# A change to a kernel

A Trainium2 kernel in raw Bass. Each change is traced through the code before it is run; then its result is given, and at the end why.

## The inputs

From the reference program:

~~~python
D_MODEL = 1024
BATCH = 1
SEQ = 256
DEPTH = 2
CHUNK = 64
EPS = 1e-6
HG_HEADS = 4
HG_DK = 128
HG_DV = 128
HG_WIDTH = HG_HEADS * HG_DV
SW_HEADS = 8
KV_HEADS = 2
GROUP = SW_HEADS // KV_HEADS
HEAD_DIM = 64
SW_WIDTH = SW_HEADS * HEAD_DIM
KV_WIDTH = KV_HEADS * HEAD_DIM
WINDOW = 128
W_CHUNKS = WINDOW // CHUNK
IN_WIDTH = 4 * HG_WIDTH + SW_WIDTH + 2 * KV_WIDTH + 2 * D_MODEL
D_FF = 3584
N_EXPERTS = 8
TOP_K = 2
N_DENSE = (DEPTH + 1) // 2
N_MOE = DEPTH // 2
PLE_DIM = 256
kernel_name = "hybrid_hgrn2_swa_moe_trunk"
_drawn_inputs = setup_inputs
def setup_inputs(seed: int = 0) -> dict:
    key = jax.random.key(seed)
    ks = jax.random.split(key, 24)
    f32 = jnp.float32
    def nrm(k, shape, fan_in):
        return jax.random.normal(k, shape, f32) * fan_in ** -0.5
    def gain(k, shape):
        return 1.0 + 0.02 * jax.random.normal(k, shape, f32)
    return {
        "x": jax.random.normal(ks[0], (BATCH, SEQ, D_MODEL), f32),
        "p": jax.random.normal(ks[1], (DEPTH, BATCH, SEQ, PLE_DIM), f32),
        "lb_logits": jax.random.normal(ks[2], (DEPTH, HG_WIDTH), f32),
        "g_mix": gain(ks[3], (DEPTH, D_MODEL)),
        "w_in": nrm(ks[4], (DEPTH, D_MODEL, IN_WIDTH), D_MODEL),
        "q_norm": gain(ks[5], (DEPTH, HEAD_DIM)),
        "k_norm": gain(ks[6], (DEPTH, HEAD_DIM)),
        "sinks": 0.5 * jax.random.normal(ks[7], (DEPTH, SW_HEADS), f32),
        "hgrn_norm": gain(ks[8], (DEPTH, HG_WIDTH)),
        "w_pa": nrm(ks[9], (DEPTH, HG_WIDTH, D_MODEL), HG_WIDTH),
        "w_pb": nrm(ks[10], (DEPTH, SW_WIDTH, D_MODEL), SW_WIDTH),
        "w_o": nrm(ks[11], (DEPTH, D_MODEL, D_MODEL), D_MODEL),
        "g_ffn": gain(ks[12], (DEPTH, D_MODEL)),
        "w_dense_gate": nrm(ks[13], (N_DENSE, D_MODEL, D_FF), D_MODEL),
        "w_dense_up": nrm(ks[14], (N_DENSE, D_MODEL, D_FF), D_MODEL),
        "w_dense_down": nrm(ks[15], (N_DENSE, D_FF, D_MODEL), D_FF),
        "w_router": nrm(ks[16], (N_MOE, D_MODEL, N_EXPERTS), D_MODEL),
        "w_moe_gate": nrm(ks[17], (N_MOE, N_EXPERTS, D_MODEL, D_FF), D_MODEL),
        "w_moe_up": nrm(ks[18], (N_MOE, N_EXPERTS, D_MODEL, D_FF), D_MODEL),
        "w_moe_down": nrm(ks[19], (N_MOE, N_EXPERTS, D_FF, D_MODEL), D_FF),
        "g_ple": gain(ks[20], (DEPTH, D_MODEL)),
        "w_ple_gate": nrm(ks[21], (DEPTH, D_MODEL, D_MODEL), D_MODEL),
        "w_ple_up": nrm(ks[22], (DEPTH, PLE_DIM, D_MODEL), PLE_DIM),
    }
def setup_inputs(seed=0):
    import zlib
    import numpy as np
    out = dict(_drawn_inputs(seed))
    spreads = {}
    factors = {'q_norm': 6.389, 'k_norm': 3.697, 'sinks': 8.0, 'g_ple': 8.0}
    for name, (base, spread) in spreads.items():
        noise = np.random.default_rng([zlib.crc32(name.encode()), seed]).standard_normal(out[name].shape)
        drawn = base * np.exp(spread * noise) if base else spread * noise
        out[name] = __import__('jax').numpy.asarray(drawn.astype(out[name].dtype))
    for name, factor in factors.items():
        out[name] = (out[name] * factor).astype(out[name].dtype)
    return out
~~~

## The kernel

This version passes the check below. Parts that the changes do not touch are left out, as marked.

~~~python
from contextlib import ExitStack
import concourse.bass as bass
from concourse import mybir
ALU = mybir.AluOpType
ACT = mybir.ActivationFunctionType
F32 = mybir.dt.float32
F32R = mybir.dt.float32r
I32 = mybir.dt.int32
U8 = mybir.dt.uint8
AX_X = mybir.AxisListType.X
P = 128
BANK = 512
# ... lines 13 to 17 left out
KV_HEADS = 2
HEAD_DIM = 64
# ... lines 20 to 25 stand in the diff
F_LEAST = 1e-19
def build_trunk(nc, x_in, p_in, lb_logits, g_mix, w_in, q_norm, k_norm, sinks, hgrn_norm, w_pa, w_pb, w_o,
                g_ffn, w_dense_gate, w_dense_up, w_dense_down, w_router, w_moe_gate, w_moe_up, w_moe_down,
                g_ple, w_ple_gate, w_ple_up, out):
    _, SEQ, D = x_in.shape
    DEPTH = p_in.shape[0]
    PLE = p_in.shape[3]
    IN = w_in.shape[2]
    D_FF = w_dense_gate.shape[2]
    EXPERTS = w_moe_gate.shape[1]
    TILES = SEQ // P
    KD = D // P
    HW = HEADS * P
# ... lines 39 to 48 stand in the diff
    F, Q, G, QA, KVA, I, GATES = range(7)
    IN_COLUMNS = [(HW, BANK), (0, BANK), (3 * HW, BANK), (4 * HW, BANK), (4 * HW + SW, 2 * KV), (2 * HW, BANK)]
# ... lines 51 to 53 left out
    PER_STEP = 2 * KD * BANK // UNIT + BANK // P * D // UNIT
    G_UNITS = KD * BANK // UNIT
    D_UNITS = BANK // P * D // UNIT
    PER_ITEM = STEPS * PER_STEP
# ... lines 58 to 60 left out
        for c0, width in IN_COLUMNS:
# ... lines 62 to 93 left out
    MOE = UP1 + 1
# ... lines 95 to 99 left out
    FIRST_ENDS = [(0, 3), (1, 2)]
# ... lines 101 to 110 left out
    def item_up(s):
        return item_gate(s) + G_UNITS
    def item_down(s):
        return item_up(s + 1) + G_UNITS if s + 1 < STEPS else PER_ITEM - D_UNITS
    with ExitStack() as ctx:
        def sb(name, shape, dt=F32):
            return ctx.enter_context(nc.sbuf_tensor(name, shape, dt))
        def sem(name):
            return ctx.enter_context(nc.semaphore(name))
        raw = sb("raw", [P, RAW_SLOTS, UNIT])
        w_hi = sb("w_hi", [P, SLOTS, UNIT], F32R)
        w_lo = sb("w_lo", [P, SLOTS, UNIT], F32R)
        x = sb("x", [P, TILES, D])
        normed = sb("normed", [P, TILES, D])
        hT = [sb("hT_hi", [P, KD, SEQ], F32R), sb("hT_lo", [P, KD, SEQ], F32R)]
        inner = [sb("inner_hi", [P, 4 * SEQ], F32R), sb("inner_lo", [P, 4 * SEQ], F32R)]
        innerT = [a[:, :].rearrange("p (k t) -> p k t", k=4) for a in inner]
# ... lines 128 to 133 left out
        x_slots = wide[:, 1024:2048]
        gain_rows = wide[:, 2048:3072]
        y_rows = wide[:, 3072:4096]
# ... lines 137 to 141 left out
        spread = [innerT[0][:, t, P:2 * P] for t in range(TILES)]
        last_y = [[a[:, 4 * half:4 * half + 4, P:2 * P] for half in range(2)] for a in hT]
# ... lines 144 to 159 left out
        pick = qk_mem[:, 0:256].rearrange("p (t s) -> p t s", t=TILES)
        p_tok = sb("p_tok", [P, TILES, PLE])
        ident = sb("ident", [P, P])
        later = sb("later", [P, P])
        ones = sb("ones", [P, P])
        column = sb("column", [P, P])
# ... lines 166 to 171 left out
        before = sb("before", [P, EXPERTS, EXPERTS])
# ... lines 173 to 201 left out
        pair_a, pair_b = pairs_mem[:, 0], pairs_mem[:, 1]
        rank = sb("rank", [P, TILES, EXPERTS])
        chosen = sb("chosen", [P, TILES, EXPERTS])
        gate_w = sb("gate_w", [P, TILES, EXPERTS])
# ... lines 206 to 220 stand in the diff
        sum_token = sb("sum_token", [P, 1], I32)
        pad_row = sb("pad_row", [P, 1])
# ... lines 223 to 226 left out
        n_items = sb("n_items", [P, 1])
        n_items_i = sb("n_items_i", [P, 2], I32)
        ps = ctx.enter_context(nc.psum_tensor("ps", [P, 8, BANK], F32))
        x_rows = nc.dram_tensor("x_rows", [SEQ + P, D], F32)
        x_sum = nc.dram_tensor("x_sum", [SEQ + P, D], F32)
        slot_rows = nc.dram_tensor("slot_rows", [P * ITEMS, 2], F32)
        GATE, UP, TRA, TRB = 4, 5, 6, 7
        def banks(b, n=1):
            return ps[:, b:b + n, :].rearrange("p b n -> p (b n)")
# ... lines 236 to 244 left out
        raw_filled = [sem(f"raw{s}_filled") for s in range(RAW_SLOTS)]
# ... lines 246 to 248 left out
        high_ready = sem("high_ready")
        low_ready = sem("low_ready")
        units_used = sem("units_used")
# ... lines 252 to 282 left out
        slots_loaded = sem("slots_loaded")
# ... lines 284 to 343 left out
        gatheredT_ready = sem("gatheredT_ready")
        spread_ready = sem("spread_ready")
        slot_next_ready = sem("slot_next_ready")
        item_silu = sem("item_silu")
# ... lines 348 to 350 left out
        item_actT = sem("item_actT")
        item_y_done = sem("item_y_done")
# ... lines 353 to 358 stand in the diff
        item_combined = sem("item_combined")
# ... lines 360 to 377 left out
        def _(sp):
            def load_unit(n, source, items=0):
                if n >= RAW_SLOTS:
                    sp.wait_ge(low_ready, n - RAW_SLOTS + 1 + items * PER_ITEM)
# ... lines 382 to 384 left out
            for k in range(UNIT // BANK):
                cols = slice(k * SEQ, (k + 1) * SEQ)
# ... lines 387 to 424 left out
            for piece, (t, half) in enumerate(PIECES):
                cols = slice(half * BANK, (half + 1) * BANK)
# ... lines 427 to 430 left out
        def _(pool):
            steps = [0]
            def link(ins):
                steps[0] += 1
                ins.then_inc(pool_step, 1)
                pool.wait_ge(pool_step, steps[0])
# ... lines 437 to 456 left out
            def fetch_slots():
# ... lines 458 to 461 left out
                pool.dma_start(x_rows[SEQ:SEQ + P, :], normed[:, 0, :]).then_inc(rows_stored, 16)
                pool.wait_ge(rows_stored, 32)
                pool.wait_ge(sums_stored, 32)
# ... lines 465 to 468 left out
                for t in range(TILES):
                    for n in range(TOP_K):
                        pool.wait_ge(spare_written, TOP_K * t + n + 1)
                        nc.gpsimd.tensor_tensor(pool_spare[:, :], minus_half[:, 0:1], minus_half[:, 0:1],
                                                ALU.add).then_inc(spare_written, 1)
                        nc.gpsimd.indirect_dma_start(out=slot_rows[:, :], out_offset=bass.IndirectOffsetOnAxis(codes[:, t, n:n + 1], 0),
                                                     in_=entries[:, t, n, :], in_offset=None).then_inc(slot_rows_stored, 16)
                pool.wait_ge(slot_rows_stored, 16 + 16 * TILES * TOP_K)
                pool.wait_ge(spare_written, TILES * TOP_K + 1)
                nc.gpsimd.tensor_tensor(pool_spare[:, :], minus_half[:, 0:1], minus_half[:, 0:1], ALU.add).then_inc(spare_written, 1)
                pool.dma_start(slots[:, :, :], slot_rows[:, :].rearrange("(s i) c -> s i c", i=ITEMS)).then_inc(slot_rows_loaded, 16)
# ... lines 480 to 482 left out
                with pool.Fori(0, count) as t:
                    pool.wait_ge(item_y_ready, t * 2 + 2)
                    pool.wait_ge(sums_stored, t * 16 + 32)
                    pool.wait_ge(sum_token_ready, t + 1)
# ... lines 487 to 500 stand in the diff
                pool.dma_start(x[:, :, :], x_sum[0:SEQ, :].rearrange("(t p) d -> p t d", p=P)).then_inc(x_summed, 16)
            for layer in range(DEPTH):
# ... lines 503 to 506 left out
                if layer == 0:
                    pool.wait_ge(pads_written, 1)
                    pool.dma_start(slot_rows[:, :].rearrange("(s i) c -> s i c", i=ITEMS), slots[:, :, :]).then_inc(slot_rows_stored, 16)
                if layer:
                    pool.wait_ge(merged_transposed, 4 * DEPTH)
                    pool.dma_start(gain_rows, g_ffn[layer:layer + 1, :].to_broadcast([P, D])).then_inc(gains_loaded, 16)
                    nc.gpsimd.memset(y_rows, 0.0).then_inc(item_y_ready, 2)
# ... lines 514 to 518 left out
        def _(act_e):
            split = [0]
            def keep_up(used, items=0, end=None):
                while split[0] < (used + SLOTS if end is None else min(used + SLOTS, end)):
                    n = split[0]
                    act_e.wait_ge(raw_filled[n % RAW_SLOTS], 16 * (n // RAW_SLOTS + 1) + items * (16 * PER_ITEM // RAW_SLOTS))
                    if n >= SLOTS:
                        act_e.wait_ge(units_used, n - SLOTS + 1 + items * PER_ITEM)
                    nc.scalar.activation(w_hi[:, n % SLOTS, :], raw[:, n % RAW_SLOTS, :], ACT.Copy).then_inc(high_ready, 1)
                    split[0] += 1
# ... lines 529 to 659 left out
            def dense():
                act_e.wait_ge(rstd_ready, 2)
                for s in range(STEPS):
# ... lines 663 to 666 left out
                    if s < STEPS - 1:
                        keep_up(DENSE0 + (item_down(s - 1) + D_UNITS - 1 if s else item_up(s) + G_UNITS))
                        for t in range(TILES):
                            act_e.wait_ge(act_transposed, TILES * s + t + 1)
                            nc.scalar.activation(innerT[0][:, :, t * P:(t + 1) * P], banks(6 + t).rearrange("p (k t) -> p k t", k=4),
                                                 ACT.Copy).then_inc(actT_high, 1)
                for part in range(2):
                    keep_up(DENSE0 + item_down(STEPS - 2) + part)
                    act_e.wait_ge(act_transposed, TILES * STEPS)
                    act_e.wait_ge(units_used, DENSE0 + item_down(STEPS - 2) + part + 1)
                    if part:
                        act_e.wait_ge(actT_ready, TILES * (STEPS - 1) + part)
                    nc.scalar.activation(last_act(innerT[0], part), last_act_ps(part), ACT.Copy).then_inc(actT_high, 1)
                keep_up(PLE0 - 1)
            def take_ple_up(t):
                if t == 0:
                    act_e.wait_ge(ple_up_tile0, 1)
                else:
                    act_e.wait_ge(units_used, UP1 + 1)
                nc.scalar.activation(ple_up[:, t, :], banks(2 * t, 2), ACT.Copy).then_inc(ple_up_taken, 1)
            def experts():
# ... lines 688 to 693 left out
                for t in range(TILES):
                    nc.scalar.activation(gate_w[:, t, :], gate_w[:, t, :], ACT.Exp, scale=rstd[:, t:t + 1]).then_inc(route_exps, 1)
# ... lines 696 to 740 stand in the diff
                        if half == 0:
                            act_e.wait_ge(sums_stored, t * 16 + 48)
# ... lines 743 to 749 stand in the diff
                    item(t)
                split[0] -= PER_ITEM
# ... lines 752 to 754 left out
            def embedding(layer, items=0):
# ... lines 756 to 762 left out
                if layer == 0:
                    act_e.wait_ge(units_used, base + GATE_UNITS)
# ... lines 765 to 768 left out
                else:
                    for piece, (t, half) in enumerate(PIECES):
                        if piece < 3:
                            act_e.wait_ge(out_pieces, 3 * PLE1_OUT + piece + 1)
                        else:
                            act_e.wait_ge(units_used, base + GATE_UNITS + items * PER_ITEM)
# ... lines 775 to 780 left out
            def first_high_part(part):
# ... lines 782 to 786 left out
                cols = slice(k * BANK, (k + count) * BANK)
# ... lines 788 to 823 left out
        def _(dve):
            steps = [0]
            def link(ins):
                steps[0] += 1
                ins.then_inc(vector_step, 1)
                dve.wait_ge(vector_step, steps[0])
            split = [0]
            def keep_up(used, items=0, end=None):
                while split[0] < (used + SLOTS if end is None else min(used + SLOTS, end)):
                    n = split[0]
                    dve.wait_ge(high_ready, n + 1 + items * PER_ITEM)
                    nc.vector.tensor_tensor(w_lo[:, n % SLOTS, :], raw[:, n % RAW_SLOTS, :],
                                            w_hi[:, n % SLOTS, :].bitcast(F32), ALU.subtract).then_inc(low_ready, 1)
                    split[0] += 1
            def low(part, full, cols):
                return nc.vector.tensor_tensor(part[1][cols], full, part[0][cols].bitcast(F32), ALU.subtract)
# ... lines 840 to 994 left out
            def mixer(layer):
# ... lines 996 to 1050 left out
                for t in range(TILES):
                    for h in range(HEADS):
                        cols = slice(h * P, (h + 1) * P)
# ... lines 1054 to 1136 left out
            def route():
                e2 = [P, TILES, EXPERTS, EXPERTS]
                dve.wait_ge(logits_done, 1)
                nc.vector.tensor_copy(logit_parts, banks(GATE)[0:2 * EXPERTS, 0:SEQ]).then_inc(logits_copied, 1)
# ... lines 1141 to 1150 left out
                nc.vector.tensor_scalar(chosen[:, :, :], rank[:, :, :], TOP_K - 0.5, None, ALU.is_lt).then_inc(chosen_ready, 1)
# ... lines 1152 to 1154 left out
                count_ps = banks(TRA)[:, TILES * EXPERTS:(TILES + 1) * EXPERTS]
                link(nc.vector.scalar_tensor_tensor(place[:, :, :], place_ps, 1.0, chosen[:, :, :], ALU.add, ALU.mult))
                for t in range(TILES):
                    last = nc.vector.tensor_scalar(pick[:, t, :], column[:, :], 1.0, place[:, t, 0:1], ALU.add, ALU.is_equal)
                last.then_inc(picks_ready, 1)
# ... lines 1160 to 1167 stand in the diff
                dve.wait_ge(route_exps, TILES)
                link(nc.vector.tensor_tensor(gate_w[:, :, :], gate_w[:, :, :], chosen[:, :, :], ALU.mult))
                link(nc.vector.reduce_sum(top[:, :], gate_w[:, :, :], AX_X))
                link(nc.vector.reciprocal(top[:, :], top[:, :]))
                link(nc.vector.tensor_tensor(gate_w[:, :, :], gate_w[:, :, :],
                                             top[:, :].unsqueeze(2).to_broadcast([P, TILES, EXPERTS]), ALU.mult))
# ... lines 1174 to 1180 stand in the diff
                shift = pair_a[:, 1, 0, :]
# ... lines 1182 to 1192 stand in the diff
                nc.vector.tensor_scalar(codes[:, :, 0], code_max[:, :], -1.0, None, ALU.add)
                nc.vector.scalar_tensor_tensor(codes[:, :, 1], code_sum[:, :], -1.0, code_max[:, :], ALU.add,
                                               ALU.subtract).then_inc(codes_ready, 1)
            def place_gates():
                link(nc.vector.tensor_tensor(first_gate, gate_w[:, :, :], first_code, ALU.mult))
                nc.vector.reduce_sum(entries[:, :, 0, 1], first_gate, AX_X)
# ... lines 1199 to 1215 stand in the diff
                nc.vector.tensor_copy(slot_now[:, 0:1], banks(TRB)[:, 0:1])
                nc.vector.tensor_scalar(slot_now[:, 1:2], table, float(SEQ), None, ALU.add)
                nc.vector.tensor_scalar(slot_now[:, 2:3], table, float(SEQ - P), None, ALU.add)
                link(nc.vector.tensor_scalar(pad_now[:, :], table, 0.0, pad_row[:, 0:1], ALU.is_equal, ALU.mult))
                link(nc.vector.scalar_tensor_tensor(slot_token[:, :], table, float(SEQ), pad_now[:, :], ALU.add, ALU.add))
            def experts():
# ... lines 1222 to 1224 left out
                keep_up(UP1)
                keep_up(MOE - 1)
# ... lines 1227 to 1234 stand in the diff
                            first_slots()
                        keep_up(MOE + item_gate(s) + G_UNITS, t)
                        if s:
                            actT_low_part(s - 1)
# ... lines 1239 to 1248 stand in the diff
                            place_gates()
                        if first and s == 3:
                            extras()
                        if s == 4:
                            dve.wait_ge(slot_rows_loaded, 16)
                            dve.wait_ge(sums_stored, t * 16 + 48)
                            nc.vector.tensor_copy(sum_token[:, :], slot_token[:, :]).then_inc(sum_token_ready, 1)
                            dve.wait_ge(sum_token_ready, t + 2)
                            token = slots[:, bass.ds(t + 1, 1), 0]
                            nc.vector.tensor_copy(slot_token[:, :], token).then_inc(tokens_ready, 1)
                            nc.vector.tensor_copy(slot_next[:, 0:1], slots[:, bass.ds(t + 1, 1), 1])
                            nc.vector.tensor_copy(slot_next[:, 1:2], token)
                            nc.vector.tensor_scalar(slot_next[:, 2:3], token, -float(P), None,
                                                    ALU.add).then_inc(slot_next_ready, 1)
# ... lines 1263 to 1269 stand in the diff
                        for tile in range(TILES):
                            spot = nc.vector.tensor_scalar(spread[tile], column[:, :], slot_now[:, tile + 1:tile + 2], None,
# ... lines 1272 to 1274 left out
                    dve.wait_ge(slot_next_ready, t + 1)
                    dve.wait_ge(item_act, t * STEPS + STEPS)
# ... lines 1277 to 1284 stand in the diff
                dve.wait_ge(counted, 1)
                last_item = dve.value_load(n_items_i[0:1, 1:2], min_val=EXPERTS - 1, max_val=EXPERTS + EXTRA - 1)
# ... lines 1287 to 1289 left out
                split[0] -= PER_ITEM
                item(last_item, last=True)
# ... lines 1292 to 1299 stand in the diff
                    xv = x[:, tile, half * BANK:(half + 1) * BANK]
                    nc.vector.tensor_tensor(xv, xv, banks(2 * tile + half), ALU.add).then_inc(item_added, 1)
# ... lines 1302 to 1311 left out
            def split_p(layer):
                dve.wait_ge(pT_high, layer + 1)
                low(inner, banks(P_BANK[layer]), (slice(None), slice(0, PLE * TILES))).then_inc(pT_ready, 1)
            def embedding(layer, items=0):
# ... lines 1316 to 1326 left out
                for piece, (t, half) in enumerate(PIECES):
                    cols = slice(half * BANK, (half + 1) * BANK)
# ... lines 1329 to 1341 left out
            def first_low_part(part):
# ... lines 1343 to 1347 left out
                cols = slice(k * BANK, (k + count) * BANK)
# ... lines 1349 to 1378 left out
        def _(pe):
            def products(o, x_parts, x_cols, n, width, k, cols, first, last, items=0):
                parts = [a[:, n % SLOTS, :].rearrange("p (k n) -> p k n", n=width)[:, k, cols] for a in (w_hi, w_lo)]
                if (n, k) in FIRST_COUNT:
                    pe.wait_ge(first_low, FIRST_COUNT[n, k])
                elif k == 0 or (n, k) in FIRST_ENDS:
                    pe.wait_ge(low_ready, n + 1 + items * PER_ITEM)
# ... lines 1386 to 1391 stand in the diff
                nc.tensor.matmul(o, x_parts[0][x_cols], parts[1], start=False, stop=False)
                return nc.tensor.matmul(o, x_parts[1][x_cols], parts[0], start=False, stop=last)
            def mm(o, lhsT, rhs, start, stop):
                return nc.tensor.matmul(o, lhsT, rhs, start=start, stop=stop)
# ... lines 1396 to 1420 left out
            def columns(k, t):
                return (slice(None), k, slice(t * P, (t + 1) * P))
# ... lines 1423 to 1464 left out
            def first_products(k):
                whole = (0, k) in FIRST_ENDS
                outs = [banks(COLUMN_BANK[F] + t) for t in range(TILES)]
                high, low = (a[:, 0, k * BANK:(k + 1) * BANK] for a in (w_hi, w_lo))
# ... lines 1469 to 1537 left out
            def attention_scores(layer, a):
                for h in range(4):
                    for queries in CHUNKS if a else [slice(0, P)]:
                        for v in range(KV_HEADS):
                            group = slice(v * HEAD_DIM, (v + 1) * HEAD_DIM)
                            tokens = slice(a * P + queries.start, a * P + queries.stop)
# ... lines 1544 to 1740 left out
                last.then_inc(places_done, 1)
            def gather_first():
# ... lines 1743 to 1749 stand in the diff
            def slot_table():
                for n in range(TILES):
                    for own in CHUNKS:
                        last = mm(banks(TRB)[own, 0:2], pick[:, n, own], slot_columns[:, n, :], n == 0, n == TILES - 1)
# ... lines 1754 to 1760 stand in the diff
                flip_half(x, NORM_BANK[2], half, x_transposed)
            def experts():
# ... lines 1763 to 1772 left out
                def item(t, is_last=False):
                    def step_product(first_unit, bank, first=False):
                        for k in range(KD):
                            if first and k % 4 == 0:
                                pe.wait_ge(gatheredT_ready, t * 2 + k // 4 + 1)
                            last = products(banks(bank), hT, columns(k, 0), MOE + first_unit + k // 4, BANK, k % 4,
                                            slice(0, BANK), k == 0, k == KD - 1, t)
                            if k % 4 == 3:
                                last.then_inc(units_used, 1)
# ... lines 1782 to 1792 stand in the diff
                            pe.wait_ge(item_silu, t * STEPS + s)
                        step_product(item_gate(s), GATE, s == 0)
# ... lines 1795 to 1800 left out
                        if s:
                            pe.wait_ge(item_actT, t * STEPS + s)
                            for k in range(4):
                                for half in range(2):
                                    last = down_tile(s - 1, k, half)
                                if k % 2:
                                    last.then_inc(units_used, 1)
                                if s == STEPS - 1 and k == 1:
                                    flip(s)
# ... lines 1810 to 1826 stand in the diff
                            spread_piece(tile, 1)
# ... lines 1828 to 1834 stand in the diff
                    for k in range(2):
                        for half in range(2):
                            last = down_tile(STEPS - 1, k, half)
                    last.then_inc(units_used, 1)
                    for half in range(2):
# ... lines 1840 to 1843 left out
                        else:
                            last.then_inc(units_used, 1)
# ... lines 1846 to 1897 left out
~~~

## The check

Each version is built for the chip and then run in the instruction-level simulator with its race detector on. The run must end, and the outputs must be finite and agree with the reference within bounds. A version can fail by a data race, a semaphore race, a deadlock, NaN or inf, wrong values, a read of memory that it has not written, or a refusal by the build. The simulator fills memory that was never written with NaN and refuses most reads of bytes that still belong to an earlier tile. The race detector takes semaphore waits and drains, with what follows from them, as order. Queue order serves between TensorE's matmuls and transposes, except in the row-tile case below; on another engine it does not order a compute instruction's write after an earlier compute instruction's read, whatever the distance. It also counts as data races, when nothing orders them, two engines on one PSUM bank and 32-partition quadrant, reads included; two matmuls from different row tiles of one tiling mode into one bank and quadrant; and two Pool instructions in which different Q7 cores both read or both write the same 16 partitions, the cores being counted from each operand's start partition. A wait on an engine's compute instruction covers its earlier compute instructions. Most reads of SBUF or PSUM bytes last written under another tensor's name are refused, padding included.

## Change 1, to the kernel above

~~~diff
--- before.py
+++ after.py
@@ -20,6 +20,7 @@
 TOP_K = 2
 RAW_SLOTS = 6
 SLOTS = 3
+ROWS = 88
 UNIT = 2048
 WAKE = 9
 MASKED = -1e30
@@ -39,10 +40,10 @@
     SW = SW_HEADS * HEAD_DIM
     KV = KV_HEADS * HEAD_DIM
     STEPS = D_FF // BANK
-    EXTRA = 3
+    EXTRA = 5
     ITEMS = EXPERTS + EXTRA + 1
     assert DEPTH == 2 and TILES == 2 and D == 1024 and HW == BANK and SW == BANK and D_FF % BANK == 0
-    assert PLE == 2 * P and TOP_K * SEQ < (EXTRA + 1) * (P + 1) and KV * 2 == 256
+    assert PLE == 2 * P and SEQ <= 3 * ROWS and 2 * TOP_K * SEQ < (EXTRA + 1) * (2 * ROWS + 1) and KV * 2 == 256
     assert IN == 4 * HW + SW + 2 * KV + 2 * D
     def rows(w, k0, n):
         return w[k0 * P:(k0 + n) * P, :].rearrange("(k p) n -> p k n", p=P)
@@ -206,15 +207,18 @@
         top = sb("top", [P, TILES])
         place = sb("place", [P, TILES, EXPERTS])
         over = sb("over", [P, EXPERTS])
+        over_twice = sb("over_twice", [P, EXPERTS])
+        over_items = sb("over_items", [P, EXPERTS])
         over_before = sb("over_before", [P, EXPERTS])
         extra_of = sb("extra_of", [P, EXTRA, EXPERTS])
+        second_of = sb("second_of", [P, EXTRA, EXPERTS])
         slot_columns = sb("slot_columns", [P, TILES, 2])
         slots = sb("slots", [P, ITEMS, 2])
         entries = sb("entries", [P, TILES, TOP_K, 2])
         codes = sb("codes", [P, TILES, TOP_K], I32)
         code_max = sb("code_max", [P, TILES])
         code_sum = sb("code_sum", [P, TILES])
-        code_base, code_over, code, first_code, first_gate = (pair_b[:, :, n, :] for n in range(5))
+        code_base, code_over, code, first_code, first_gate, code_twice = (pair_b[:, :, n, :] for n in range(6))
         slot_now = sb("slot_now", [P, 3])
         slot_next = sb("slot_next", [P, 3])
         slot_token = sb("slot_token", [P, 1], I32)
@@ -353,6 +357,8 @@
         item_y_ready = sem("item_y_ready")
         last_y_high = sem("last_y_high")
         last_y_low = sem("last_y_low")
+        end_unit_high = sem("end_unit_high")
+        end_unit_low = sem("end_unit_low")
         sums_stored = sem("sums_stored")
         sum_token_ready = sem("sum_token_ready")
         x_summed = sem("x_summed")
@@ -487,14 +493,14 @@
                     pool.wait_ge(spare_written, t * 2 + spares)
                     nc.gpsimd.tensor_tensor(pool_spare[:, :], minus_half[:, 0:1], minus_half[:, 0:1],
                                             ALU.add).then_inc(spare_written, 1)
-                    nc.gpsimd.indirect_dma_start(out=x_sum[:, :], out_offset=bass.IndirectOffsetOnAxis(sum_token[:, 0:1], 0),
-                                                 in_=y_rows, in_offset=None, compute_op=ALU.add).then_inc(sums_stored, 16)
+                    nc.gpsimd.indirect_dma_start(out=x_sum[:, :], out_offset=bass.IndirectOffsetOnAxis(sum_token[0:ROWS, 0:1], 0),
+                                                 in_=y_rows[0:ROWS, :], in_offset=None, compute_op=ALU.add).then_inc(sums_stored, 16)
                     pool.wait_ge(tokens_ready, t + 1)
                     pool.wait_ge(spare_written, t * 2 + spares + 1)
                     nc.gpsimd.tensor_tensor(pool_spare[:, :], minus_half[:, 0:1], minus_half[:, 0:1],
                                             ALU.add).then_inc(spare_written, 1)
-                    nc.gpsimd.indirect_dma_start(out=x_slots, out_offset=None, in_=x_rows[:, :],
-                                                 in_offset=bass.IndirectOffsetOnAxis(slot_token[:, 0:1], 0)).then_inc(slots_loaded, 16)
+                    nc.gpsimd.indirect_dma_start(out=x_slots[0:ROWS, :], out_offset=None, in_=x_rows[:, :],
+                                                 in_offset=bass.IndirectOffsetOnAxis(slot_token[0:ROWS, 0:1], 0)).then_inc(slots_loaded, 16)
                 pool.wait_ge(sums_stored, count * 16 + 32)
                 pool.wait_ge(spare_written, count * 2 + spares)
                 nc.gpsimd.tensor_tensor(pool_spare[:, :], minus_half[:, 0:1], minus_half[:, 0:1], ALU.add).then_inc(spare_written, 1)
@@ -696,45 +702,55 @@
                 take_ple_up(0)
                 for half in range(2):
                     act_e.wait_ge(gathered, half + 1)
-                    nc.scalar.activation(hT[0][:, 4 * half:4 * half + 4, 0:P],
-                                         banks(GATE + half).rearrange("p (k s) -> p k s", k=4),
+                    nc.scalar.activation(hT[0][:, 4 * half:4 * half + 4, 0:ROWS],
+                                         banks(GATE + half).rearrange("p (k s) -> p k s", k=4)[:, :, 0:ROWS],
                                          ACT.Copy).then_inc(gatheredT_high, 4)
                 take_ple_up(1)
                 keep_up(MOE)
                 act_e.wait_ge(counted, 1)
                 last_item = act_e.value_load(n_items_i[0:1, 1:2], min_val=EXPERTS - 1, max_val=EXPERTS + EXTRA - 1)
                 count = last_item + 1
+                def end_unit_high_parts(t):
+                    n = split[0]
+                    act_e.wait_ge(raw_filled[n % RAW_SLOTS], 16 * (n // RAW_SLOTS + 1) + t * (16 * PER_ITEM // RAW_SLOTS))
+                    act_e.wait_ge(units_used, n - SLOTS + 1 + t * PER_ITEM)
+                    for half, ready in ((0, end_unit_high), (1, high_ready)):
+                        cols = slice(half * D, (half + 1) * D)
+                        nc.scalar.activation(w_hi[:, n % SLOTS, cols], raw[:, n % RAW_SLOTS, cols], ACT.Copy).then_inc(ready, 1)
+                    split[0] += 1
                 def item(t, last=False):
                     def actT_high_part(s):
                         act_e.wait_ge(item_act_transposed, t * STEPS + s + 1)
-                        nc.scalar.activation(innerT[0][:, :, s % 2 * P:(s % 2 + 1) * P],
-                                             banks(TRA).rearrange("p (k t) -> p k t", k=4),
+                        nc.scalar.activation(innerT[0][:, :, s % 2 * P:s % 2 * P + ROWS],
+                                             banks(TRA).rearrange("p (k t) -> p k t", k=4)[:, :, 0:ROWS],
                                              ACT.Copy).then_inc(item_actT_high, 1)
                     for s in range(STEPS):
                         keep_up(MOE + item_gate(s) + G_UNITS, t)
                         act_e.wait_ge(units_used, t * PER_ITEM + MOE + item_gate(s) + G_UNITS)
-                        nc.scalar.activation(act[s % 2], banks(GATE), ACT.Silu).then_inc(item_silu, 1)
+                        nc.scalar.activation(act[s % 2][0:ROWS], banks(GATE)[0:ROWS], ACT.Silu).then_inc(item_silu, 1)
                         if s:
                             actT_high_part(s - 1)
                         keep_up(MOE + item_up(s) + G_UNITS, t)
                         if s == STEPS - 1:
                             actT_high_part(s)
-                        if s:
+                        if last and s == STEPS - 1:
+                            end_unit_high_parts(t)
+                        elif s:
                             keep_up(MOE + item_down(s - 1) + D_UNITS - (s == STEPS - 1), t)
                     keep_up(MOE + PER_ITEM - D_UNITS, t)
                     if last:
                         act_e.wait_ge(item_y_done, t + 1)
-                        nc.scalar.activation(last_y[0][0], banks(0).rearrange("p (k s) -> p k s", k=4),
+                        nc.scalar.activation(last_y[0][0][0:ROWS], banks(0).rearrange("p (k s) -> p k s", k=4)[0:ROWS],
                                              ACT.Copy).then_inc(last_y_high, 1)
                         keep_up(MOE + PER_ITEM - 1, t)
                         act_e.wait_ge(units_used, t * PER_ITEM + MOE + PER_ITEM)
-                        nc.scalar.activation(last_y[0][1], banks(1).rearrange("p (k s) -> p k s", k=4),
+                        nc.scalar.activation(last_y[0][1][0:ROWS], banks(1).rearrange("p (k s) -> p k s", k=4)[0:ROWS],
                                              ACT.Copy).then_inc(last_y_high, 1)
                         return
                     for half in range(2):
                         act_e.wait_ge(gathered, t * 2 + 3 + half)
-                        nc.scalar.activation(hT[0][:, 4 * half:4 * half + 4, 0:P],
-                                             banks(GATE + half).rearrange("p (k s) -> p k s", k=4),
+                        nc.scalar.activation(hT[0][:, 4 * half:4 * half + 4, 0:ROWS],
+                                             banks(GATE + half).rearrange("p (k s) -> p k s", k=4)[:, :, 0:ROWS],
                                              ACT.Copy).then_inc(gatheredT_high, 4)
                     keep_up(MOE + PER_ITEM - 1, t)
                     for half in range(2):
@@ -743,7 +759,7 @@
                             act_e.wait_ge(item_y_done, t + 1)
                         else:
                             act_e.wait_ge(units_used, t * PER_ITEM + MOE + PER_ITEM)
-                        nc.scalar.activation(y_rows[:, half * BANK:(half + 1) * BANK], banks(half),
+                        nc.scalar.activation(y_rows[0:ROWS, half * BANK:(half + 1) * BANK], banks(half)[0:ROWS],
                                              ACT.Copy).then_inc(item_y_ready, 1)
                     keep_up(MOE + PER_ITEM, t)
                 with act_e.Fori(0, last_item) as t:
@@ -1160,8 +1176,10 @@
                 link(nc.vector.reduce_max(top[:, :], logits[:, :, :], AX_X))
                 nc.vector.tensor_tensor(gate_w[:, :, :], logits[:, :, :], top[:, :].unsqueeze(2).to_broadcast([P, TILES, EXPERTS]),
                                         ALU.subtract).then_inc(top_ready, 1)
-                link(nc.vector.tensor_scalar(over[:, :], count_ps, P + 0.5, None, ALU.is_gt))
-                link(nc.vector.reduce_sum(n_items[:, :], over[:, :], AX_X))
+                nc.vector.tensor_scalar(over[:, :], count_ps, ROWS + 0.5, None, ALU.is_gt)
+                link(nc.vector.tensor_scalar(over_twice[:, :], count_ps, 2 * ROWS + 0.5, None, ALU.is_gt))
+                link(nc.vector.tensor_tensor(over_items[:, :], over[:, :], over_twice[:, :], ALU.add))
+                link(nc.vector.reduce_sum(n_items[:, :], over_items[:, :], AX_X))
                 nc.vector.tensor_scalar(n_items_i[:, 0:1], n_items[:, :], float(EXPERTS), None, ALU.add)
                 nc.vector.tensor_scalar(n_items_i[:, 1:2], n_items[:, :], float(EXPERTS - 1), None, ALU.add).then_inc(counted, 1)
                 keep_up(UP1 - 1)
@@ -1174,7 +1192,7 @@
                 nc.vector.tensor_copy(slot_columns[:, :, 0:1], gate_w[:, :, 0:1]).then_inc(gates_ready, 1)
             def over_experts():
                 pa1 = pair_a[:, 0, :, :]
-                link(nc.vector.tensor_tensor(pa1, over[:, :].unsqueeze(1).to_broadcast([P, EXPERTS, EXPERTS]), before[:, :, :], ALU.mult))
+                link(nc.vector.tensor_tensor(pa1, over_items[:, :].unsqueeze(1).to_broadcast([P, EXPERTS, EXPERTS]), before[:, :, :], ALU.mult))
                 link(nc.vector.reduce_sum(over_before[:, :], pa1, AX_X))
             def place_codes():
                 tokens = [P, TILES, EXPERTS]
@@ -1182,11 +1200,13 @@
                 link(nc.vector.scalar_tensor_tensor(code_base, column[:, 0:EXPERTS].unsqueeze(1).to_broadcast(tokens), 1.0 - ITEMS,
                                                     chosen[:, :, :], ALU.add, ALU.mult))
                 nc.vector.scalar_tensor_tensor(code, place[:, :, :], float(ITEMS), code_base, ALU.mult, ALU.add)
-                link(nc.vector.scalar_tensor_tensor(shift, column[:, 0:EXPERTS], float(ITEMS * P - EXPERTS), over_before[:, :],
+                link(nc.vector.scalar_tensor_tensor(shift, column[:, 0:EXPERTS], float(ITEMS * ROWS - EXPERTS), over_before[:, :],
                                                     ALU.add, ALU.subtract))
-                link(nc.vector.scalar_tensor_tensor(code_over, place[:, :, :], P + 0.5, shift.unsqueeze(1).to_broadcast(tokens),
+                nc.vector.tensor_scalar(code_twice, place[:, :, :], 2 * ROWS + 0.5, float(ITEMS * ROWS - 1), ALU.is_gt, ALU.mult)
+                link(nc.vector.scalar_tensor_tensor(code_over, place[:, :, :], ROWS + 0.5, shift.unsqueeze(1).to_broadcast(tokens),
                                                     ALU.is_gt, ALU.mult))
                 link(nc.vector.tensor_tensor(code, code, code_over, ALU.subtract))
+                link(nc.vector.tensor_tensor(code, code, code_twice, ALU.subtract))
                 nc.vector.reduce_sum(code_sum[:, :], code, AX_X)
                 link(nc.vector.reduce_max(code_max[:, :], code, AX_X))
                 link(nc.vector.tensor_tensor(first_code, code, code_max[:, :].unsqueeze(2).to_broadcast(tokens), ALU.is_equal))
@@ -1199,17 +1219,21 @@
                 link(nc.vector.tensor_tensor(first_code, gate_w[:, :, :], first_gate, ALU.subtract))
                 nc.vector.reduce_sum(entries[:, :, 1, 1], first_code, AX_X).then_inc(entries_ready, 1)
             def extras():
-                link(nc.vector.tensor_tensor(over[:, :], over[:, :], column[:, 0:EXPERTS], ALU.mult))
+                nc.vector.tensor_tensor(over[:, :], over[:, :], column[:, 0:EXPERTS], ALU.mult)
+                link(nc.vector.tensor_tensor(over_twice[:, :], over_twice[:, :], column[:, 0:EXPERTS], ALU.mult))
                 for r in range(EXTRA):
-                    last = nc.vector.scalar_tensor_tensor(extra_of[:, r, :], over_before[:, :], float(r), over[:, :],
+                    nc.vector.scalar_tensor_tensor(extra_of[:, r, :], over_before[:, :], float(r), over[:, :],
+                                                   ALU.is_equal, ALU.mult)
+                    last = nc.vector.scalar_tensor_tensor(second_of[:, r, :], over_before[:, :], float(r - 1), over_twice[:, :],
                                                           ALU.is_equal, ALU.mult)
                 link(last)
+                link(nc.vector.tensor_tensor(extra_of[:, :, :], extra_of[:, :, :], second_of[:, :, :], ALU.add))
                 link(nc.vector.reduce_sum(extra_expert[:, :], extra_of[:, :, :], AX_X))
                 nc.vector.tensor_copy(item_expert_i[:, EXPERTS:ITEMS - 1], extra_expert[:, :]).then_inc(routed, 1)
             def gathered_low(half):
                 dve.wait_ge(gatheredT_high, 4 * half + 4)
-                low(hT, banks(GATE + half).rearrange("p (k s) -> p k s", k=4),
-                    (slice(None), slice(4 * half, 4 * half + 4), slice(0, P))).then_inc(gatheredT_ready, 1)
+                low(hT, banks(GATE + half).rearrange("p (k s) -> p k s", k=4)[:, :, 0:ROWS],
+                    (slice(None), slice(4 * half, 4 * half + 4), slice(0, ROWS))).then_inc(gatheredT_ready, 1)
             def first_slots():
                 dve.wait_ge(slots_done, 1)
                 table = banks(TRB)[:, 1:2]
@@ -1227,8 +1251,8 @@
                 def item(t, first=False, last=False):
                     def actT_low_part(s):
                         dve.wait_ge(item_actT_high, t * STEPS + s + 1)
-                        low(innerT, banks(TRA).rearrange("p (k t) -> p k t", k=4),
-                            (slice(None), slice(None), slice(s % 2 * P, (s % 2 + 1) * P))).then_inc(item_actT, 1)
+                        low(innerT, banks(TRA).rearrange("p (k t) -> p k t", k=4)[:, :, 0:ROWS],
+                            (slice(None), slice(None), slice(s % 2 * P, s % 2 * P + ROWS))).then_inc(item_actT, 1)
                     for s in range(STEPS):
                         if first and s == 0:
                             keep_up(MOE, t)
@@ -1239,10 +1263,12 @@
                         keep_up(MOE + item_up(s) + G_UNITS - (s > 0), t)
                         dve.wait_ge(units_used, t * PER_ITEM + MOE + item_up(s) + G_UNITS)
                         dve.wait_ge(item_silu, t * STEPS + s + 1)
-                        nc.vector.scalar_tensor_tensor(act[s % 2], act[s % 2], slot_now[:, 0:1], banks(UP),
+                        nc.vector.scalar_tensor_tensor(act[s % 2][0:ROWS], act[s % 2][0:ROWS], slot_now[0:ROWS, 0:1], banks(UP)[0:ROWS],
                                                        ALU.mult, ALU.mult).then_inc(item_act, 1)
                         if first and s == 0:
                             over_experts()
+                        if first and 0 < s < 4:
+                            keep_up(MOE + item_up(s) + G_UNITS, t)
                         if first and s == 1:
                             place_codes()
                         if first and s == 2:
@@ -1263,7 +1289,19 @@
                         if s == STEPS - 1:
                             keep_up(MOE + item_up(s) + G_UNITS, t)
                             actT_low_part(s)
-                        if s:
+                        if last and s == STEPS - 1:
+                            n = split[0]
+                            for half in range(2):
+                                if half == 0:
+                                    dve.wait_ge(end_unit_high, 1)
+                                else:
+                                    dve.wait_ge(high_ready, n + 1 + t * PER_ITEM)
+                                cols = slice(half * D, (half + 1) * D)
+                                nc.vector.tensor_tensor(w_lo[:, n % SLOTS, cols], raw[:, n % RAW_SLOTS, cols],
+                                                        w_hi[:, n % SLOTS, cols].bitcast(F32), ALU.subtract).then_inc(
+                                                            low_ready if half else end_unit_low, 1)
+                            split[0] += 1
+                        elif s:
                             keep_up(MOE + item_down(s - 1) + D_UNITS - (s == STEPS - 1), t)
                     keep_up(MOE + PER_ITEM - D_UNITS, t)
                     if last:
@@ -1277,8 +1315,8 @@
                     nc.vector.tensor_copy(slot_now[:, :], slot_next[:, :]).then_inc(slot_copied, 1)
                     for half in range(2):
                         dve.wait_ge(gatheredT_high, KD * (t + 1) + 4 * half + 4)
-                        low(hT, banks(GATE + half).rearrange("p (k s) -> p k s", k=4),
-                            (slice(None), slice(4 * half, 4 * half + 4), slice(0, P))).then_inc(gatheredT_ready, 1)
+                        low(hT, banks(GATE + half).rearrange("p (k s) -> p k s", k=4)[:, :, 0:ROWS],
+                            (slice(None), slice(4 * half, 4 * half + 4), slice(0, ROWS))).then_inc(gatheredT_ready, 1)
                     dve.wait_ge(slot_copied, t + 1)
                 item(0, True)
                 split[0] -= PER_ITEM
@@ -1292,8 +1330,8 @@
                 split[0] -= PER_ITEM
                 def last_low(half):
                     dve.wait_ge(last_y_high, half + 1)
-                    nc.vector.tensor_tensor(last_y[1][half], banks(half).rearrange("p (k s) -> p k s", k=4),
-                                            last_y[0][half].bitcast(F32), ALU.subtract).then_inc(last_y_low, 1)
+                    nc.vector.tensor_tensor(last_y[1][half][0:ROWS], banks(half).rearrange("p (k s) -> p k s", k=4)[0:ROWS],
+                                            last_y[0][half][0:ROWS].bitcast(F32), ALU.subtract).then_inc(last_y_low, 1)
                 def add_last(piece):
                     tile, half = PIECES[piece]
                     dve.wait_ge(item_combined, piece + 1)
@@ -1386,6 +1424,8 @@
                 nc.tensor.matmul(o, x_parts[0][x_cols], parts[0], start=first, stop=False)
                 nc.tensor.matmul(o, x_parts[0][x_cols], parts[1], start=False, stop=False)
                 return nc.tensor.matmul(o, x_parts[1][x_cols], parts[0], start=False, stop=last)
+            def piece_products_k(o, x_parts, x_cols, n, width, k, cols, first, last, items):
+                return piece_products(o, x_parts, x_cols, n, k, cols, first, last)
             def piece_products(o, x_parts, x_cols, n, k, cols, first, last):
                 parts = [a[:, n % SLOTS, :].rearrange("p (k n) -> p k n", n=D)[:, k, cols] for a in (w_hi, w_lo)]
                 nc.tensor.matmul(o, x_parts[0][x_cols], parts[0], start=first, stop=False)
@@ -1743,7 +1783,7 @@
                 pe.wait_ge(picks_ready, 1)
                 for k in range(KD):
                     for t in range(TILES):
-                        last = mm(banks(GATE, 2)[:, k * P:(k + 1) * P], normed[:, t, k * P:(k + 1) * P], pick[:, t, :],
+                        last = mm(banks(GATE, 2)[:, k * P:k * P + ROWS], normed[:, t, k * P:(k + 1) * P], pick[:, t, 0:ROWS],
                                   t == 0, t == TILES - 1)
                     if k % 4 == 3:
                         last.then_inc(gathered, 1)
@@ -1754,7 +1794,7 @@
                 last.then_inc(slots_done, 1)
             def spread_piece(t, half):
                 for part in range(2):
-                    last = mm(banks(2 * t + half), spread[t], last_y[part][half], part == 0, part == 1)
+                    last = mm(banks(2 * t + half), spread[t][0:ROWS], last_y[part][half][0:ROWS], part == 0, part == 1)
                 last.then_inc(item_combined, 1)
             def flip_summed_x(half):
                 pe.wait_ge(item_added, 2 * half + 2)
@@ -1782,11 +1822,11 @@
                     def flip(s):
                         pe.wait_ge(item_act, t * STEPS + s + 1)
                         for k in range(4):
-                            last = nc.tensor.transpose(banks(TRA)[:, k * P:(k + 1) * P], act[s % 2][:, k * P:(k + 1) * P],
-                                                       ident[:, :])
+                            last = nc.tensor.transpose(banks(TRA)[:, k * P:k * P + ROWS], act[s % 2][0:ROWS, k * P:(k + 1) * P],
+                                                       ident[0:ROWS, 0:ROWS])
                         last.then_inc(item_act_transposed, 1)
-                    def down_tile(s, k, half):
-                        return products(banks(half), innerT, columns(k, s % 2), MOE + item_down(s) + k // 2, D, k % 2,
+                    def down_tile(s, k, half, whole=True):
+                        return (products if whole else piece_products_k)(banks(half), innerT, columns(k, s % 2), MOE + item_down(s) + k // 2, D, k % 2,
                                         slice(half * BANK, (half + 1) * BANK), s == 0 and k == 0, s == STEPS - 1 and k == 3, t)
                     for s in range(STEPS):
                         if s:
@@ -1810,17 +1850,20 @@
                     if is_last:
                         pe.wait_ge(item_actT, t * STEPS + STEPS)
                         for k in range(4):
-                            last = down_tile(STEPS - 1, k, 0)
+                            if k == 2:
+                                pe.wait_ge(end_unit_low, 1)
+                            last = down_tile(STEPS - 1, k, 0, k != 2)
                         last.then_inc(item_y_done, 1)
-                        for k in range(3):
+                        for k in range(2):
                             last = down_tile(STEPS - 1, k, 1)
-                            if k == 1:
-                                last.then_inc(units_used, 1)
+                        last.then_inc(units_used, 1)
                         pe.wait_ge(spread_ready, 1)
                         pe.wait_ge(last_y_low, 1)
                         for tile in range(TILES):
                             spread_piece(tile, 0)
-                        down_tile(STEPS - 1, 3, 1).then_inc(units_used, 1)
+                        for k in range(2, 4):
+                            last = down_tile(STEPS - 1, k, 1)
+                        last.then_inc(units_used, 1)
                         flip_summed_x(0)
                         pe.wait_ge(last_y_low, 2)
                         for tile in range(TILES):
@@ -1828,7 +1871,8 @@
                         return
                     pe.wait_ge(slots_loaded, t * 16 + 16)
                     for k in range(KD):
-                        last = nc.tensor.transpose(banks(GATE, 2)[:, k * P:(k + 1) * P], x_slots[:, k * P:(k + 1) * P], ident[:, :])
+                        last = nc.tensor.transpose(banks(GATE, 2)[:, k * P:k * P + ROWS], x_slots[0:ROWS, k * P:(k + 1) * P],
+                                                   ident[0:ROWS, 0:ROWS])
                         if k % 4 == 3:
                             last.then_inc(gathered, 1)
                     pe.wait_ge(item_actT, t * STEPS + STEPS)
~~~

### Trace

1. The diff, in order.
- Constants: `ROWS = 88`, `EXTRA = 5` (ITEMS = 14), a new capacity assertion.
- Buffers: `over_twice`, `over_items`, `second_of`; `code_twice` is plane 5 of `pair_b`.
- Semaphores: `end_unit_high`, `end_unit_low`.
- Pool: scatter and gather DMAs cover partitions 0:88.
- Scalar engine: copies narrowed to 88 slots or 88 rows; `end_unit_high_parts` splits one unit in halves on the last item.
- Vector engine: counts, codes and extras handle a second overflow item; an extra `keep_up` at s = 1..3 of the first item; narrowed operands; the split unit's low half-parts.
- TensorE: narrowed gather, transposes and spread; `piece_products_k`; `down_tile(..., whole)`; a new order at the end of the last item.

2. Capacity. An expert with at least 89 tokens takes one extra item and with at least 177 takes two, so six extras would need at least 531 assignments. There are 512. The assertion reads 1024 < 6·177 = 1062, and 256 ≤ 264 excludes a third overflow. `last_item` is at most 12 and `slots` has 14 columns, so `bass.ds(t + 1, 1)` with t ≤ 11 stays inside.

3. Codes. For a chosen expert e, `code` − 1 = (place−1)·14 + e. Above 88, `shift` = e + 14·88 − 8 − over_before is subtracted, leaving (place−89)·14 + 8 + over_before. Above 176, a further 14·88 − 1 leaves (place−177)·14 + 9 + over_before. Unchosen entries have place 0 and stay 0. `code_twice` is written without a link, but the linked `code_over` follows on the same engine, and a wait covers earlier instructions. `extras()` matches `over_before` with r for the first extra and r − 1 for the second, which agrees with those codes.

4. Could columns 88:128 of `hT` and `innerT` hurt, since `columns(k, t)` still takes 128? They give product rows 88:128 in PSUM. Every reader is cut: `banks(GATE)[0:ROWS]`, `banks(UP)[0:ROWS]`, `banks(half)[0:ROWS]`, and `y_rows[0:ROWS, ...]` in the DMA. The dense phase wrote all of `innerT[0]` (`t * P:(t + 1) * P`) in the same tensor. Whoever last wrote those `hT` columns is in lines left out, but the changed code adds no different-name access there.

5. Operands. `transpose(banks(TRA)[:, k * P:k * P + ROWS], act[s % 2][0:ROWS, ...], ident[0:ROWS, 0:ROWS])` has 88 contraction rows and a [128, 88] output, inside one bank. `spread[t][0:ROWS]` against `last_y[part][half][0:ROWS]` contracts over 88 and writes 512 columns. All start at partition 0. In the items, rows at and above 88 of `act` and `x_slots` are no longer read.

6. Unit numbers. G_UNITS = 2, D_UNITS = 2, STEPS = 7, PER_ITEM = 42. Relative to MOE, the last step has gate 34-35, up 36-37, down(5) 38-39, down(6) 40-41.

7. Added `keep_up` at s = 1..3. At s = 1, up(1) is 6-7, so Vector goes on through unit 10. It needs high 10, which needs `units_used` at MOE + 8, and that was waited for just above. The Scalar engine reaches it after `actT_high_part(0)`, whose transpose TensorE issues once `item_act` 1 is in. Nothing in this chain waits on the Vector instruction that is waiting. s = 3 has the same form with up(3) at 18-19.

8. The split unit. At s = 6 of the last item, `keep_up(MOE + item_up(s) + G_UNITS, t)` ends with split at MOE + 41, so n is unit 41. Reuse of its slot needs unit 38 finished: `act_e.wait_ge(units_used, n - SLOTS + 1 + t * PER_ITEM)` asks for MOE + 39. The first half (columns 0:1024) increments `end_unit_high`; the second increments `high_ready`. Vector mirrors this: half 0 gives `end_unit_low`, half 1 waits for `high_ready` and gives `low_ready`. Each count rises once per unit, so later targets hold.

9. Does this stall? TensorE increments for unit 38 before `flip(6)`, and Scalar takes that flip before the split. At the end TensorE increments for unit 40 before waiting for `last_y_low`, which lets Scalar's unit 43 proceed. No cycle shows in the printed lines.

10. TensorE's consumption, half 0 of the last item:
- k = 0: unit 40, inner k 0; `products` waits for `low_ready` MOE + 41 (plus t·42).
- k = 1: unit 40, inner k 1; no wait, covered by the previous one.
- k = 2: unit 41, inner k 0; `pe.wait_ge(end_unit_low, 1)`, then `piece_products_k`, which calls `piece_products` and reads columns 0:1024. Scalar's half is covered through Vector's wait on `end_unit_high`.
- k = 3: `down_tile(STEPS - 1, k, 0, k != 2)` calls `products` with n = MOE + 41 and inner k = 3 % 2 = 1, reading columns 1024:2048 of both `w_hi` and `w_lo`.

11. Does `products` wait at that k = 3? Its tests are `if (n, k) in FIRST_COUNT` and `elif k == 0 or (n, k) in FIRST_ENDS`. Here k is 1. `FIRST_ENDS = [(0, 3), (1, 2)]` does not hold (MOE + 41, 1). The filling of `FIRST_COUNT` is left out; its wait is on `first_low`, the semaphore of the first units' parts, which does not signal this late write. So no wait for `low_ready` MOE + 42 is issued.

12. Could another wait cover the second half? `item_actT` at t·7 + 7 comes from `actT_low_part(6)`, which Vector issues before the split. `end_unit_low` comes from half 0, also before half 1. A completion covers earlier instructions, never later ones. The `products` wait of k = 0 stops at unit 40. The first wait for unit 41's `low_ready` is in `down_tile(STEPS - 1, 2, 1)`, after these reads.

13. Thus Vector's write of `w_lo[:, n % SLOTS, 1024:2048]` and TensorE's read of those bytes have no order. Scalar's write of the same half of `w_hi` is likewise unordered: `end_unit_low` rests on `end_unit_high`, the first half only. The Trainium skill's architecture overview says the engines run in parallel and are ordered only by semaphores. In the earlier version one `low_ready` increment stood for the whole unit, so the wait at inner k 0 covered inner k 1; using `end_unit_low` at k = 2 takes that cover away.

14. The remaining tail: half 1 with k = 2 waits for `low_ready`, k = 3 follows it, and `units_used` still rises once per unit. `spread_piece(tile, 0)` writes banks 0 and 2 while bank 1 stays open, a different bank. The raw reload waits for `low_ready`, which the second half gives.

15. Weighing. Capacity, codes, shapes and counts hold as far as printed. The fault is the missing order before the k = 3 product of half 0 on the last item, which every run reaches. By timing the half could be ready and the values right, but the detector judges by order, so the forecast is a data race on unit 41's second half in `w_lo` and `w_hi`.

Verdict before the run: it fails with a data race (chance of passing: 6 in 100).

### Result

The version failed with a data race.

~~~text
RaceCondition: Single-core race (core 0)
READ(w_hi) without proper synchronization with prior op WRITE(w_hi) which is Activation instruction #819, but this READ is only synchronized with Activation instructions through #818.
Prior Instruction I-2090 : ACT Activation out=[dt.float32r@w_hi_set+5120:[[6144, 128], [1, 1024]]] in=[dt.float32@raw_set+11264:[[12288, 128], [1, 1024]], 0, 1, 0] func=ActivationFunctionType.Copy  update:S[high_ready]++1
Current Instruction I-9192 :  PE Matmult out=[dt.float32@ps_set:[[4096, 128], [1, 512]]] in=[dt.float32r@w_hi_set+5120:[[6144, 128], [1, 512]], dt.float32r@inner_hi_set+768:[[1024, 128], [1, 128]]] start_tensor_calc=False stop_tensor_calc=False tile_size=(128, 128) tile_position=(0, 0) 
~~~

## Trying a fix

Steps 10 to 13 found this fault. In the message, the PE read at `w_hi_set+5120` is slot 2, column 1024, and `inner_hi_set+768` is k = 3; Activation #819 wrote that half and incremented `high_ready`, while the read is ordered only through #818.

~~~diff
--- before.py
+++ after.py
@@ -1853,4 +1853,6 @@
                             if k == 2:
                                 pe.wait_ge(end_unit_low, 1)
+                            elif k == 3:
+                                pe.wait_ge(low_ready, t * PER_ITEM + MOE + PER_ITEM)
                             last = down_tile(STEPS - 1, k, 0, k != 2)
                         last.then_inc(item_y_done, 1)
~~~

Unit MOE + 41 makes `low_ready` reach MOE + 42 + t * 42, the new target. That increment is Vector's second half, which itself waited for `high_ready`, so both `w_lo` and `w_hi` are ordered before k = 3. Producing it needs only `units_used` through unit 38, already given, so no cycle arises. The k = 2 product keeps its early start. The remaining risk is a second fault in left-out tail lines that the race hid. Chance of passing: 87 in 100.

The patched version passed the check.

The patched version passed, which confirms that the order missing at k = 3 was the only fault the check finds here; it was not run on a chip. The patch cures the fault. It gives up no split: k = 2 still waits only for `end_unit_low`. The forecast's "needs only `units_used` through unit 38" is false: the Scalar half also stands behind `raw_filled` and `actT_high_part(s)`, neither of which needs this k = 3 product.

## Why change 1 failed

In the passing kernel the `products` wait for `low_ready` at inner k 0 stood for the whole unit, so inner k 1 needed none of its own.

The deciding rule is the Trainium skill's architecture overview: engines run in parallel and only semaphores order them. A chip could therefore read stale weights too; this was not tried on one.

The trace in hindsight. The forecast was right, and steps 10 to 13 decided it. One detail of step 10 is too wide: with half 0 the reads take only `slice(0, BANK)` of each row, so columns 0:512 at k = 2 and 1024:1536 at k = 3; the latter still lie in the unordered second half. Step 2's bound t ≤ 11 is too small: Vector's block under `if s == 4:` has no test of `last` and also runs in `item(last_item, last=True)`, so t reaches 12 and `bass.ds(t + 1, 1)` takes column 13, the last of 14 and still inside. Step 11 left open how `FIRST_COUNT` is filled, in lines left out; the message settles that no covering wait came from there. Step 4 left the last writer of the `hT` columns open, and step 6's unit numbers lean on `item_gate`, not printed; the patched version's pass shows that the checker objects to neither. Step 13 named the second halves of both `w_lo` and `w_hi`. The message reports `w_hi`, and the single added wait orders both.

To carry over. When a buffer that one increment used to announce is filled in parts with separate semaphores, list every read of each part and find its wait, especially reads that relied on a wait issued only at the first part.
